# A change to a kernel

A Trainium2 kernel in raw Bass. Each change is traced through the code before it is run; then its result is given, and at the end why.

## The inputs

From the reference program:

~~~python
D_MODEL = 1024
BATCH = 1
SEQ = 2048
DEPTH = 2
N_MIXERS = 2
N_GLA = (DEPTH + 1) // 2
N_POOL = DEPTH // 2
GLA_HEADS = 4
GLA_KD = D_MODEL // 2
GLA_VD = D_MODEL
GLA_DK = GLA_KD // GLA_HEADS
GLA_DV = GLA_VD // GLA_HEADS
GLA_GATE_RANK = 16
GLA_GATE_NORMALIZER = 16.0
GLA_CHUNK = 64
GLA_IN = 2 * GLA_KD + 2 * GLA_VD + GLA_GATE_RANK
POOL_EXPAND = 2
POOL_WIDTH = POOL_EXPAND * D_MODEL
POOL_WINDOWS = (2, 4, 8, 16)
POOL_GROUPS = len(POOL_WINDOWS)
POOL_GW = POOL_WIDTH // POOL_GROUPS
DEEPNORM_ALPHA = (2.0 * DEPTH) ** 0.25
DEEPNORM_BETA = (8.0 * DEPTH) ** -0.25
LN_EPS = 1e-5
RMS_EPS = 1e-6
kernel_name = "gla_pool_interleaved_deepnorm"
_drawn_inputs = setup_inputs
def setup_inputs(seed: int = 0) -> dict:
    key = jax.random.key(seed)
    ks = jax.random.split(key, 16)
    f32 = jnp.float32
    nrm = lambda k, s, sc: (jax.random.normal(k, s, f32) * sc)
    return {
        "x": jax.random.normal(ks[0], (BATCH, SEQ, D_MODEL), f32),
        "gla_w_in": nrm(ks[1], (N_GLA, D_MODEL, GLA_IN), D_MODEL ** -0.5),
        "gla_w_gk": nrm(ks[2], (N_GLA, GLA_GATE_RANK, GLA_KD), GLA_GATE_RANK ** -0.5),
        "gla_b_gk": nrm(ks[3], (N_GLA, GLA_KD), 0.02),
        "gla_norm_w": 1.0 + nrm(ks[4], (N_GLA, GLA_DV), 0.02),
        "gla_w_out": nrm(ks[5], (N_GLA, GLA_VD, D_MODEL), GLA_VD ** -0.5 * DEEPNORM_BETA),
        "pool_w_in": nrm(ks[6], (N_POOL, D_MODEL, 2 * POOL_WIDTH), D_MODEL ** -0.5),
        "pool_w_grp": nrm(ks[7], (N_POOL, POOL_GROUPS, POOL_GW, POOL_GW), POOL_GW ** -0.5),
        "pool_b_grp": nrm(ks[8], (N_POOL, POOL_GROUPS, POOL_GW), 0.02),
        "pool_scale": 1.0 + nrm(ks[9], (N_POOL, POOL_WIDTH), 0.02),
        "pool_w_out": nrm(ks[10], (N_POOL, POOL_WIDTH, D_MODEL), POOL_WIDTH ** -0.5 * DEEPNORM_BETA),
        "ln_g": 1.0 + nrm(ks[11], (DEPTH, D_MODEL), 0.02),
        "ln_b": nrm(ks[12], (DEPTH, D_MODEL), 0.02),
    }
def setup_inputs(seed=0):
    import zlib
    import numpy as np
    out = dict(_drawn_inputs(seed))
    spreads = {}
    factors = {'gla_b_gk': 8.0, 'gla_norm_w': 8.0, 'pool_b_grp': 8.0, 'pool_scale': 8.0}
    for name, (base, spread) in spreads.items():
        noise = np.random.default_rng([zlib.crc32(name.encode()), seed]).standard_normal(out[name].shape)
        drawn = base * np.exp(spread * noise) if base else spread * noise
        out[name] = __import__('jax').numpy.asarray(drawn.astype(out[name].dtype))
    for name, factor in factors.items():
        out[name] = (out[name] * factor).astype(out[name].dtype)
    return out
~~~

## The kernel

This version passes the check below. Parts that the changes do not touch are left out, as marked.

~~~python
import concourse.bass as bass
from concourse import mybir
from contextlib import ExitStack
F32 = mybir.dt.float32
F32R = mybir.dt.float32r
I32 = mybir.dt.int32
ALU = mybir.AluOpType
ACT = mybir.ActivationFunctionType
ds = bass.ds
P = 128
SEQ = 2048
D = 1024
KT = D // P
HEADS = 4
DK = 128
DV = 256
CHUNK = 64
GATE_RANK = 16
GATE_NORMALIZER = 16.0
NT = SEQ // P
BLK = 512
NB = SEQ // BLK
KD = HEADS * DK
VD = HEADS * DV
# ... lines 25 to 29 left out
MT = POOL_W // P
# ... lines 31 to 35 left out
DMA = 16
class Program:
    V_RAW, V_PREFETCHED = 4, 2
    ROWS, ROWS_PREFETCHED = 4, 4
# ... lines 40 to 42 left out
    def __init__(self, nc, ctx, a):
        self.nc, self.at, self.a = nc, SBUF_START, a
        sems = lambda name, n: [ctx.enter_context(nc.semaphore(f"{name}{i}")) for i in range(n)]
        self.ps = ctx.enter_context(nc.psum_tensor("banks", [P, 8, BLK], F32))
        scratch = lambda name, shape: nc.dram_tensor(name, shape, F32).ap()
        self.w_fused = scratch("w_fused", [MT, P, KT, P])
        self.q_tiles, self.k_tiles, self.kn_tiles = (scratch(n, [NT, P, KD]) for n in ("q_tiles", "k_tiles", "kn_tiles"))
        self.v_tiles, self.g_tiles = (scratch(n, [NT, P, VD]) for n in ("v_tiles", "g_tiles"))
# ... lines 51 to 57 stand in the diff
        self.decay = self.place("decay", [P, HEADS, SEQ // CHUNK])
        self.b_gk = self.place("b_gk", [P, HEADS])
        self.norm_w = self.place("norm_w", [P, DV // P])
        self.b_grp = self.place("b_grp", [P, MT])
        self.scale = self.place("scale", [P, MT])
# ... lines 63 to 66 left out
        self.ln_at = self.at
        self.x_hi = self.place("x_hi", [P, KT, SEQ], F32R)
        self.x_lo = self.place("x_lo", [P, KT, SEQ], F32R)
        self.stream_at = self.at
        self.v_raw_at = SBUF_END - self.V_RAW * BLK * 4
        self.at = self.v_raw_at
# ... lines 73 to 75 left out
        self.rows_at = SBUF_END - self.ROWS * D * 4
        self.at = self.rows_at
        self.rows = [self.place(f"rows{s}", [P, D]) for s in range(self.ROWS)]
        self.rows_loaded = sems("rows_loaded", self.ROWS)
        self.at = self.rows_at
        self.out_raw = [self.place(f"out_raw{s}", [P, D]) for s in range(self.ROWS)]
        self.out_raw_loaded = sems("out_raw_loaded", self.ROWS)
        self.mix_raw_at = self.rows_at - 2 * KT * P * 4
        self.at = self.mix_raw_at
        self.mix_raw = [self.place(f"mix_raw{s}", [P, KT, P]) for s in range(2)]
        self.mix_loaded = sems("mix_loaded", 2)
        self.out_m_at = self.mix_raw_at - self.BT * 4
        self.at = self.out_m_at
        self.m_raw0 = self.place("m_raw0", [P, self.BT])
        self.m_loaded = sems("m_loaded", self.M_RAW)
    def place(self, name, shape, dtype=F32):
        size = 4
        for n in shape[1:]:
            size *= n
        t = self.nc.alloc_sbuf_tensor_at(name, shape, dtype, offset=self.at)
        self.at += (size + 31) // 32 * 32
        return t
    def prefetch_values(self, sp):
        w_src = self.a["gla_w_in"][0].rearrange("(k p) c -> p k c", p=P)
        for k in range(self.V_PREFETCHED):
            sp.dma_start(self.v_raw[k][:], w_src[:, k, 2 * KD:2 * KD + BLK]).then_inc(self.v_loaded[k], DMA)
# ... lines 102 to 106 left out
    def prefetch_mix(self, sp):
        for t in range(self.ROWS_PREFETCHED):
            sp.dma_start(self.rows[t][:], self.x1[t * P:(t + 1) * P, :]).then_inc(self.rows_loaded[t], DMA)
# ... lines 110 to 120 left out
def split_product(nc, out, a_hi, a_lo, b_hi, b_lo, first, last):
    nc.tensor.matmul(out, a_hi, b_hi, start=first, stop=False, skip_group_check=True)
    nc.tensor.matmul(out, a_hi, b_lo, start=False, stop=False, skip_group_check=True)
    return nc.tensor.matmul(out, a_lo, b_hi, start=False, stop=last, skip_group_check=True)
def prepare(nc, p, a):
    IN, ROWS = 4, 2
    p.at = p.stream_at
# ... lines 128 to 132 left out
    t_lo = [p.place(f"p_t_lo{s}", [P, GT, P], F32R) for s in range(2)]
    out = [p.place(f"p_out{s}", [P, GW]) for s in range(2)]
    rows = [p.place(f"p_rows{s}", [P, D]) for s in range(ROWS)]
    with ExitStack() as phase:
        sem = lambda name: phase.enter_context(nc.semaphore("p_" + name))
        in_loaded = [sem(f"in_loaded{s}") for s in range(IN)]
        rows_loaded = [sem(f"rows_loaded{s}") for s in range(ROWS)]
        stored = [sem(f"stored{s}") for s in range(2)]
        (grp_loaded, g_hi, g_lo, turned, hi, lo, multiplied, copied, x_turned, x_hi, x_lo, cleared, ones_in,
         ident_in, masked, columns) = (
            sem(n) for n in ("grp_loaded", "g_hi", "g_lo", "turned", "hi", "lo", "multiplied", "copied", "x_turned",
                             "x_hi", "x_lo", "cleared", "ones_in", "ident_in", "masked", "columns"))
        src_in = a["pool_w_in"][0].rearrange("(k p) c -> k p c", p=P)
        src_grp = a["pool_w_grp"][0].rearrange("g (k p) c -> p g k c", p=P)
        turned_ps = [p.ps[:, s, :] for s in range(2)]
        out_ps = [p.ps[:, 2 + s, :] for s in range(2)]
        x_ps = [p.ps[:, 4 + 2 * s:6 + 2 * s, :].rearrange("p b (k t) -> p (b k) t", t=P) for s in range(2)]
        PAIR = 2 * KT
        XT = PAIR // 2
        GRP_AT = (0, KT // 2)
        with nc.Block() as block:
            @block.sync
            def _(sp):
                with sp.Fori(0, GROUPS // 2) as pair:
                    for i in range(PAIR):
                        s, k, n = i // KT, i % KT, pair * PAIR + i
                        if i % 2 == 0:
                            for j in (i, i + 1):
                                sp.wait_ge(turned, pair * PAIR + j + 1)
                                sp.dma_start(w_in[j % IN][:], src_in[j % KT, :, ds((pair * 2 + j // KT) * GW, GW)]
                                             ).then_inc(in_loaded[j % IN], DMA)
                        if i in GRP_AT:
                            g = pair * 2 + GRP_AT.index(i)
                            sp.wait_ge(g_lo, g)
                            sp.dma_start(w_grp[:], src_grp[:, ds(g, 1), :, :].rearrange("p o k c -> p (o k) c")
                                         ).then_inc(grp_loaded, DMA)
                        if i % 2 == 1:
                            t = i // 2
                            sp.wait_ge(x_turned, pair * XT + t + 1)
                            sp.dma_start(rows[t % ROWS][:], a["x"][0][ds((pair * XT + t) * P, P), :]
                                         ).then_inc(rows_loaded[t % ROWS], DMA)
                with nc.allow_non_contiguous_dma(reason="small parameter vectors as columns"):
                    for dst, src in ((p.b_gk, a["gla_b_gk"][0].rearrange("(h d) -> d h", d=P)),
                                     (p.norm_w, a["gla_norm_w"][0].rearrange("(j d) -> d j", d=P)),
                                     (p.b_grp, a["pool_b_grp"][0].rearrange("g (m d) -> d (g m)", d=P)),
                                     (p.scale, a["pool_scale"][0].rearrange("(m d) -> d m", d=P))):
                        sp.dma_start(dst[:], src).then_inc(columns, DMA)
                p.prefetch_values(sp)
                sp.wait_ge(columns, 4 * DMA)
                for s in range(2):
                    sp.wait_ge(stored[s], DMA * GROUPS * KT // 2)
            @block.gpsimd
            def _(pool):
                nc.gpsimd.memset(p.ident[:], 0.0).then_inc(cleared, 1)
                pool.wait_ge(cleared, 1)
                nc.gpsimd.affine_select(out=p.ident[:], in_=p.ident[:], compare_op=ALU.not_equal, fill=1.0,
                                        base=0, pattern=[[-1, P]], channel_multiplier=1).then_inc(ident_in, 1)
                nc.gpsimd.memset(p.mask[:], 1.0).then_inc(cleared, 1)
                pool.wait_ge(cleared, 2)
                nc.gpsimd.affine_select(out=p.mask[:], in_=p.mask[:], compare_op=ALU.is_ge, fill=0.0,
                                        base=0, pattern=[[0, HEADS], [1, P]], channel_multiplier=-1
                                        ).then_inc(masked, 1)
                pool.wait_ge(masked, 1)
                late = p.mask[:, :, CHUNK:P]
                nc.gpsimd.affine_select(out=late, in_=late, compare_op=ALU.is_ge, fill=0.0,
                                        base=-CHUNK, pattern=[[0, HEADS], [0, CHUNK]], channel_multiplier=1)
            @block.tensor
            def _(pe):
                pe.sem_inc(turned, IN)
                pe.sem_inc(x_turned, ROWS)
                def turn(pair, i):
                    s = i // KT
                    pe.wait_ge(in_loaded[i % IN], (pair * (PAIR // IN) + i // IN + 1) * DMA)
                    pe.wait_ge(lo, pair * PAIR + max(i - 1, 0))
                    for c in range(GT):
                        last = nc.tensor.transpose(turned_ps[i % 2][:, c * P:(c + 1) * P],
                                                   w_in[i % IN][:, c * P:(c + 1) * P], p.ident[:])
                    last.then_inc(turned, 1)
                def turn_x(pair, t):
                    pe.wait_ge(rows_loaded[t % ROWS], (pair * (XT // ROWS) + t // ROWS + 1) * DMA)
                    pe.wait_ge(x_lo, pair * XT + max(t - 1, 0))
                    for k in range(KT):
                        last = nc.tensor.transpose(x_ps[t % 2][:, k, :], rows[t % ROWS][:, k * P:(k + 1) * P],
                                                   p.ident[:])
                    last.then_inc(x_turned, 1)
                pe.wait_ge(ident_in, 1)
                with pe.Fori(0, GROUPS // 2) as pair:
                    turn(pair, 0)
                    for i in range(PAIR):
                        if i + 1 < PAIR:
                            turn(pair, i + 1)
                        if i % 2 == 1:
                            turn_x(pair, i // 2)
                        s = i // KT
                        pe.wait_ge(lo, pair * PAIR + i + 1)
                        pe.wait_ge(g_lo, pair * 2 + s + 1)
                        pe.wait_ge(copied, pair * PAIR + max(i - 1, 0))
                        for c in range(GT):
                            last = split_product(nc, out_ps[i % 2], t_hi[i % 2][:, c, :], t_lo[i % 2][:, c, :],
                                                 grp_hi[s][:, c, :], grp_lo[s][:, c, :], c == 0, c == GT - 1)
                        last.then_inc(multiplied, 1)
            @block.scalar
            def _(act):
                def copy_out(pair, i):
                    n = pair * PAIR + i
                    act.wait_ge(multiplied, n + 1)
                    act.wait_ge(stored[i % 2], (pair * KT + i // 2) * DMA)
                    nc.scalar.activation(out[i % 2][:], out_ps[i % 2], ACT.Copy).then_inc(copied, 1)
                    act.wait_ge(copied, n + 1)
                    act.dma_start(p.w_fused[ds((pair * 2 + i // KT) * GT, GT), :, i % KT, :].rearrange("m p c -> p m c"),
                                  out[i % 2][:].rearrange("p (m c) -> p m c", c=P)).then_inc(stored[i % 2], DMA)
                with act.Fori(0, GROUPS // 2) as pair:
                    for i in range(PAIR):
                        s, n = i // KT, pair * PAIR + i
                        if i in GRP_AT:
                            g = GRP_AT.index(i)
                            act.wait_ge(grp_loaded, (pair * 2 + g + 1) * DMA)
                            act.wait_ge(multiplied, pair * PAIR)
                            nc.scalar.activation(grp_hi[g][:], w_grp[:], ACT.Copy).then_inc(g_hi, 1)
                        act.wait_ge(turned, IN + n + 1)
                        act.wait_ge(multiplied, pair * PAIR + max(i - 1, 0))
                        nc.scalar.activation(t_hi[i % 2][:].rearrange("p c d -> p (c d)"), turned_ps[i % 2],
                                             ACT.Copy).then_inc(hi, 1)
                        if i % 2 == 0 and i > 0:
                            t = pair * XT + i // 2 - 1
                            act.wait_ge(x_turned, ROWS + t + 1)
                            nc.scalar.activation(p.x_hi[:, :, ds(t * P, P)], x_ps[(i // 2 - 1) % 2], ACT.Copy
                                                 ).then_inc(x_hi, 1)
                        if i >= 1:
                            copy_out(pair, i - 1)
                    t = pair * XT + XT - 1
                    act.wait_ge(x_turned, ROWS + t + 1)
                    nc.scalar.activation(p.x_hi[:, :, ds(t * P, P)], x_ps[(XT - 1) % 2], ACT.Copy).then_inc(x_hi, 1)
# ... lines 266 to 272 stand in the diff
                nc.vector.memset(p.correct[:], 1.0).then_inc(ones_in, 1)
                dve.wait_ge(ones_in, 2)
                nc.vector.memset(p.keep[:].rearrange("p (c s) -> p c s", s=CHUNK)[:, :, 0:1], 0.0)
                for g, w in enumerate(WINDOWS):
                    for t in range(w - 1):
                        nc.vector.memset(p.correct[:, g, t:t + 1], w / (t + 1.0))
                def split_x(pair, t):
                    n = pair * XT + t
                    dve.wait_ge(x_hi, n + 1)
                    nc.vector.tensor_tensor(p.x_lo[:, :, ds(n * P, P)], x_ps[t % 2],
                                            p.x_hi[:, :, ds(n * P, P)].bitcast(F32), ALU.subtract).then_inc(x_lo, 1)
                with dve.Fori(0, GROUPS // 2) as pair:
                    for i in range(PAIR):
                        s, n = i // KT, pair * PAIR + i
                        if i in GRP_AT:
                            g = GRP_AT.index(i)
                            dve.wait_ge(g_hi, pair * 2 + g + 1)
                            nc.vector.tensor_tensor(grp_lo[g][:], w_grp[:], grp_hi[g][:].bitcast(F32),
                                                    ALU.subtract).then_inc(g_lo, 1)
                        dve.wait_ge(hi, n + 1)
                        nc.vector.tensor_tensor(t_lo[i % 2][:].rearrange("p c d -> p (c d)"), turned_ps[i % 2],
                                                t_hi[i % 2][:].rearrange("p c d -> p (c d)").bitcast(F32),
                                                ALU.subtract).then_inc(lo, 1)
# ... lines 296 to 298 left out
def project(nc, p, a):
    HALVES, V_OUT, BANKS = 2, 4, 4
    p.at = p.stream_at
    v_hi = p.place("v_hi", [P, KT, BLK], F32R)
    v_lo = p.place("v_lo", [P, KT, BLK], F32R)
    v_out = [p.place(f"v_out{s}", [P, BLK]) for s in range(V_OUT)]
    v_raw = p.v_raw
    raw = [p.place(f"h_raw{s}", [P, KT, P]) for s in range(2)]
# ... lines 307 to 312 left out
    p.at = early_at
    kn_out = [p.place(f"h_kn_out{s}", [P, BLK]) for s in range(2)]
    p.at = p.v_raw_at
    k_out = [p.place(f"h_k_out{s}", [P, BLK]) for s in range(2)]
    g_out = [p.place(f"h_g_out{s}", [P, BLK]) for s in range(2)]
    p.at = p.stream_at
# ... lines 319 to 323 left out
    p.at = early_at + 2 * BLK * 4
    q_out = [p.place(f"h_q_out{s}", [P, BLK]) for s in range(2)]
    assert p.at <= p.v_raw_at
    p.at = sums_at
    sums = p.place("h_sums", [P, SEQ])
    w_hi, w_lo = [w_hi0, w_hi1], [w_lo0, w_lo1]
    phase = ExitStack()
    sem = lambda name: phase.enter_context(nc.semaphore("h_" + name))
# ... lines 332 to 341 left out
    q_stored, k_stored, kn_stored, g_stored = ([sem(f"{n}_stored{s}") for s in range(2)] for n in ("q", "k", "kn", "g"))
# ... lines 343 to 347 left out
    with phase, nc.Block() as block:
# ... lines 349 to 459 left out
        def _(act):
# ... lines 461 to 491 left out
            def head(h, last):
# ... lines 493 to 506 left out
                nc.scalar.activation(p.decay[:, ds(h, 1), :].rearrange("p o c -> p (o c)"), chunk_end[:], ACT.Exp,
                                     scale=1.0 / GATE_NORMALIZER).then_inc(exps_ready, 1)
# ... lines 509 to 520 left out
                for n in range(NB):
                    act.wait_ge(turned, h * NB + n + 1)
                    act.wait_ge(kn_stored[n % 2], (h * 2 + n // 2) * DMA)
                    nc.scalar.activation(kn_out[n % 2][:], p.ps[:, NB + n, :], ACT.Copy).then_inc(kn_copied, 1)
# ... lines 525 to 530 left out
        def _(dve):
            nc.vector.memset(rank_w[:].bitcast(F32), 0.0).then_inc(zeroed, 1)
            for n in range(HALVES * KT):
                dve.wait_ge(v_hi_done, n + 1)
                nc.vector.tensor_tensor(v_lo[:, n % KT, :], v_raw[n % p.V_RAW][:], v_hi[:, n % KT, :].bitcast(F32),
                                        ALU.subtract).then_inc(v_lo_done, 1)
            dve.wait_ge(rank_hi, 1)
            nc.vector.tensor_tensor(rank_w[:, :, GATE_RANK:2 * GATE_RANK], rank_raw[:],
                                    rank_w[:, :, 0:GATE_RANK].bitcast(F32), ALU.subtract).then_inc(rank_lo, 1)
            def part(w, s):
                dve.wait_ge(hi, w + 1)
                nc.vector.tensor_tensor(w_lo[s][:], raw[s][:], w_hi[s][:].bitcast(F32), ALU.subtract).then_inc(lo, 1)
            def head(h, last):
                dve.wait_ge(abs_done, h + 1)
                dve.wait_ge(qk_done, h * 8)
                dve.wait_ge(turned, h * NB)
# ... lines 547 to 549 left out
                nc.vector.tensor_tensor(e_k[:], e_k[:], e_q[:], ALU.subtract).then_inc(chain, 1)
# ... lines 551 to 561 left out
                nc.vector.tensor_tensor(by_chunk, chunk_end[:].unsqueeze(2).to_broadcast([P, SEQ // CHUNK, CHUNK]),
                                        by_chunk, ALU.subtract).then_inc(chain, 1)
                for n in range(NB):
                    dve.wait_ge(tiles_mm, h * 4 * NB + n + 1)
                    dve.wait_ge(q_stored[n % 2], (h * 2 + n // 2) * DMA)
                    nc.vector.scalar_tensor_tensor(out=q_out[n % 2][:], in0=p.ps[:, n, :], scalar=float(DK) ** -0.5,
                                                   in1=e_q[:, n * BLK:(n + 1) * BLK], op0=ALU.mult, op1=ALU.mult
# ... lines 569 to 571 left out
                for n in range(NB):
                    cols = slice(n * BLK, (n + 1) * BLK)
                    dve.wait_ge(tiles_mm, (h * 4 + 1) * NB + n + 1)
                    dve.wait_ge(k_stored[n % 2], (h * 2 + n // 2) * DMA)
                    nc.vector.tensor_tensor(k_out[n % 2][:], p.ps[:, n, :], e_k[:, cols], ALU.mult)
                    nc.vector.tensor_tensor(sums[:, cols], p.ps[:, n, :], sums[:, cols], ALU.mult).then_inc(qk_done, 1)
                part(h * 4 + 3, 1)
                def gate(j, n):
                    dve.wait_ge(silu, h * 8 + (j - 2) * NB + n + 1)
                    nc.vector.tensor_scalar(g_out[n % 2][:], g_out[n % 2][:], p.norm_w[:, j - 2:j - 1], None,
                                            ALU.mult).then_inc(g_done, 1)
# ... lines 583 to 588 left out
            dve.wait_ge(hi, 1)
            nc.vector.tensor_tensor(w_lo[0][:], raw[0][:], w_hi[0][:].bitcast(F32), ALU.subtract).then_inc(lo, 1)
            for s in range(V_OUT):
                dve.wait_ge(v_stored[s], HALVES * NT // V_OUT * DMA)
            with dve.Fori(0, HEADS - 1) as h:
                head(h, False)
            head(HEADS - 1, True)
def attend_and_norm(nc, p, a):
    p.at = p.ln_at
    ln_g = p.place("a_ln_g", [P, D])
    ln_b = p.place("a_ln_b", [P, D])
    w_hi = p.place("a_w_hi", [P, KT, D], F32R)
    w_lo = p.place("a_w_lo", [P, KT, D], F32R)
    q, k, kn, scores = ([p.place(f"a_{n}{s}", [P, KD]) for s in range(2)] for n in ("q", "k", "kn", "scores"))
# ... lines 603 to 610 stand in the diff
    o_lo = [p.place(f"a_o_lo{s}", [P, KT, P], F32R) for s in range(2)]
    res = p.place("a_res", [P, D])
# ... lines 613 to 621 stand in the diff
    ln_loaded, summed_squares = sem("ln_loaded"), sem("summed_squares")
    raw_loaded = [sem(f"raw_loaded{s}") for s in range(RAW)]
# ... lines 624 to 635 stand in the diff
    kv_ps = p.ps[:, 3:5, :].rearrange("p b c -> p (b c)")
    sum_ps = p.ps[:, 5, :]
    y_ps = [p.ps[:, 6 + half, :] for half in range(2)]
    LAG, TAIL = 2, 3
    def run(engine, step):
        for t in range(TAIL + 1):
            step(t, t % 2, min(t, TAIL), t // 2)
        with engine.Fori((TAIL + 1) // 2, NT // 2) as pair:
            for s in range(2):
                step(pair * 2 + s, s, TAIL, pair)
        for t in range(NT, NT + TAIL):
            step(t, t % 2, TAIL, t // 2)
    def has(t, lag, behind):
        return lag >= behind and not (isinstance(t, int) and t - behind >= NT)
    with phase, nc.Block() as block:
        @block.sync
        def _(sp):
            def load(t, s):
                for dst, src in ((q, p.q_tiles), (k, p.k_tiles), (kn, p.kn_tiles), (v, p.v_tiles)):
                    sp.dma_start(dst[s][:], src[ds(t, 1), :, :].rearrange("o p c -> (o p) c")).then_inc(in_loaded[s], DMA)
# ... lines 656 to 659 left out
            def load_w(kt):
                if kt >= RAW:
                    sp.wait_ge(w_lo_done, kt - RAW + 1)
                sp.dma_start(raw[kt % RAW][:], w_src[:, kt, :]).then_inc(raw_loaded[kt % RAW], DMA)
            load(0, 0)
            load(1, 1)
            for kt in range(RAW):
                load_w(kt)
            load_g(0, 0)
            load_g(1, 1)
            load_x(0, 0)
            load_x(1, 1)
            for ln, src in ((ln_g, a["ln_g"]), (ln_b, a["ln_b"])):
                sp.dma_start(ln[:], src[0:1, :].to_broadcast([P, D])).then_inc(ln_loaded, DMA)
            for kt in range(RAW, KT):
                load_w(kt)
            def step(t, s, lag):
                static = isinstance(t, int)
                if lag >= 1 and not (static and t + 1 >= NT):
                    sp.wait_ge(gated_done, t)
                    load_g(t + 1, 1 - s)
                if has(t, lag, TAIL):
                    sp.wait_ge(out_done, t - TAIL + 1)
                    sp.dma_start(p.x1[ds((t - TAIL) * P, P), :], out[1 - s][:]).then_inc(out_stored[1 - s], DMA)
                if lag >= LAG and not (static and t >= NT):
                    sp.wait_ge(y_read, (t - LAG) * 2 + 2)
                    load_x(t, s)
                if not (static and t + 2 >= NT):
                    sp.wait_ge(o_mm, t + 1)
                    load(t + 2, s)
            for t in range(TAIL + 1):
                step(t, t % 2, min(t, TAIL))
            with sp.Fori((TAIL + 1) // 2, NT // 2 - 1) as pair:
                for s in range(2):
                    step(pair * 2 + s, s, TAIL)
            for t in range(NT - 2, NT + TAIL):
# ... lines 696 to 701 stand in the diff
            for s in range(2):
                sp.wait_ge(out_stored[s], NT // 2 * DMA)
        @block.tensor
        def _(pe):
            def y_half(t, s, half):
                u = t - LAG
                if half == 0:
                    pe.wait_ge(o_lo_done, u + 1)
                    pe.wait_ge(w_lo_done, KT)
                    pe.wait_ge(y_read, u * 2)
                for kt in range(KT):
                    last = split_product(nc, y_ps[half], o_hi[s][:, kt, :], o_lo[s][:, kt, :],
                                         w_hi[:, kt, half * BLK:(half + 1) * BLK],
                                         w_lo[:, kt, half * BLK:(half + 1) * BLK], kt == 0, kt == KT - 1)
                last.then_inc(y_mm, 1)
# ... lines 717 to 724 stand in the diff
                for j in range(4 * b, 4 * b + 4):
                    cols = slice(j * P + c * CHUNK, j * P + (c + 1) * CHUNK)
                    h = j // 2
                    last = nc.tensor.matmul(o_ps[:, cols], st[:, j * P:(j + 1) * P],
                                            q[s][:, h * DK + c * CHUNK:h * DK + (c + 1) * CHUNK],
                                            start=False, stop=last_group, skip_group_check=True)
                return last
            def step(t, s, lag, pair):
                attends = not (isinstance(t, int) and t >= NT)
                if attends:
                    pe.wait_ge(in_loaded[s], (pair + 1) * (4 * DMA))
                    pe.wait_ge(masked, t)
                    for h in range(HEADS):
                        last = nc.tensor.matmul(score_ps[:, h * P:(h + 1) * P], k[s][:, h * P:(h + 1) * P],
# ... lines 739 to 749 stand in the diff
                    pe.wait_ge(masked, t + 1)
                    pe.wait_ge(zeroed, 1)
                    pe.wait_ge(o_read, t)
                    for b in range(2):
# ... lines 754 to 761 left out
                if has(t, lag, LAG):
                    y_half(t, s, 1)
                if attends:
                    inter(s, 1, 0, True)
                    inter(s, 1, 1, True).then_inc(o_mm, 1)
            run(pe, step)
# ... lines 768 to 774 stand in the diff
                    act.wait_ge(o_read, u)
                    nc.scalar.activation(rms[:].rearrange("p h c -> p (h c)"), sum_ps, ACT.Ln,
                                         bias=p.eps_rms[:]).then_inc(rms_mid, 1)
                    act.wait_ge(rms_mid, t)
                    nc.scalar.activation(rms[:], rms[:], ACT.Exp, scale=-0.5).then_inc(rms_done, 1)
                    act.wait_ge(gated_done, t)
                    if lag >= TAIL:
# ... lines 782 to 792 stand in the diff
                    u = t - LAG
                    act.wait_ge(moments_done, u + 1)
                    act.wait_ge(normed, u)
                    nc.scalar.activation(rstd[:], moments[:, 1:2], ACT.Ln, bias=p.eps_ln[:]).then_inc(rstd_mid, 1)
                    act.wait_ge(rstd_mid, u + 1)
                    nc.scalar.activation(rstd[:], rstd[:], ACT.Exp, scale=-0.5).then_inc(rstd_done, 1)
            run(act, step)
        @block.vector
        def _(dve):
# ... lines 802 to 805 left out
            def advance(t, s, c):
                now, then = state[(2 * s + c) % STATES], state[(2 * s + c + 1) % STATES]
                dve.wait_ge(kv_mm, t * 2 + c + 1)
                dve.wait_ge(states, t * 2 + c)
                for h in range(HEADS):
                    cols = slice(h * DV, (h + 1) * DV)
                    last = nc.vector.scalar_tensor_tensor(
                        out=then[:, cols], in0=now[:, cols], scalar=p.decay[:, h, ds(t * 2 + c, 1)],
                        in1=kv_ps[:, cols], op0=ALU.mult, op1=ALU.add)
                last.then_inc(states, 1)
            def gate(t, s, pair):
                by_head = lambda ap: ap.rearrange("p (h j c) -> p h j c", j=2, c=P)
                dve.wait_ge(rms_done, t)
                dve.wait_ge(o_lo_done, t - 1)
                nc.vector.tensor_tensor(by_head(gated[:]), by_head(o_ps),
                                        rms[:].unsqueeze(2).to_broadcast([P, HEADS, 2, P]), ALU.mult
                                        ).then_inc(o_read, 1)
                dve.wait_ge(o_read, t)
                dve.wait_ge(g_loaded[1 - s], (pair + s) * DMA)
# ... lines 825 to 841 stand in the diff
                    cols = slice(half * BLK, (half + 1) * BLK)
                    dve.wait_ge(y_mm, u * 2 + half + 1)
                    nc.vector.scalar_tensor_tensor(out=res[:, cols], in0=x[s][:, cols], scalar=ALPHA,
                                                   in1=y_ps[half], op0=ALU.mult, op1=ALU.add).then_inc(y_read, 1)
                    dve.wait_ge(y_read, u * 2 + half + 1)
                    nc.vector.bn_stats(stats[:, half, :], res[:, cols]).then_inc(stats_done, 1)
# ... lines 848 to 853 stand in the diff
                    two = square[:].rearrange("p (h j c) -> p h j c", j=2, c=P)
                    nc.vector.tensor_tensor(square_sum[:].rearrange("p (h c) -> p h c", c=P), two[:, :, 0, :],
                                            two[:, :, 1, :], ALU.add).then_inc(summed_squares, 1)
                if has(t, lag, 0):
                    dve.wait_ge(scored, t + 1)
# ... lines 859 to 883 stand in the diff
def pool_mix(nc, p, a):
    p.at = p.stream_at
    w_hi = [p.place(f"m_w_hi{s}", [P, KT, P], F32R) for s in range(2)]
    w_lo = [p.place(f"m_w_lo{s}", [P, KT, P], F32R) for s in range(2)]
    h_in, win_a, win_b = (p.place(f"m_{n}", [P, PAD + SEQ]) for n in ("h", "win_a", "win_b"))
    z = p.place("m_z", [P, SEQ])
    assert p.at <= p.out_m_at
    raw, rows, loaded, rows_loaded, ROWS = p.mix_raw, p.rows, p.mix_loaded, p.rows_loaded, p.ROWS
    phase = ExitStack()
    sem = lambda name: phase.enter_context(nc.semaphore("m_" + name))
    stored, hi, lo, h_mm, z_mm, h_copied, silu, chain, pooled, mixed, x_turned, x_hi, x_lo = (
        sem(n) for n in ("stored", "hi", "lo", "h_mm", "z_mm", "h_copied", "silu", "chain", "pooled", "mixed",
                         "x_turned", "x_hi", "x_lo"))
# ... lines 897 to 899 left out
    REUSED_FROM = 12
    def x_banks(t):
        first = t % 2 * NB + (0 if t >= REUSED_FROM else 2)
        return p.ps[:, first:first + 2, :].rearrange("p b (k t) -> p (b k) t", t=P)
    def x_part(x, t):
        return x[:, :, t * P:(t + 1) * P]
    with phase, nc.Block() as block:
        @block.sync
        def _(sp):
            for t in range(p.ROWS_PREFETCHED, NT):
                if t >= ROWS:
                    sp.wait_ge(x_turned, t - ROWS + 1)
                sp.dma_start(rows[t % ROWS][:], p.x1[t * P:(t + 1) * P, :]).then_inc(rows_loaded[t % ROWS], DMA)
            with sp.Fori(1, MT) as m:
                sp.wait_ge(lo, m * 2)
# ... lines 915 to 917 left out
            sp.wait_ge(x_turned, NT)
# ... lines 919 to 924 left out
        def _(pe):
# ... lines 926 to 931 left out
            for what, n in FIRST:
                if what == "x":
# ... lines 934 to 936 left out
                    elif n >= 2:
                        pe.wait_ge(x_lo, n - 1)
# ... lines 939 to 941 left out
                    last.then_inc(x_turned, 1)
                else:
                    s = "hz".index(what)
                    pe.wait_ge(lo, s + 1)
                    pe.wait_ge(x_lo, (n + 1) * NB)
                    product(s, n)
            with pe.Fori(1, MT) as m:
                for s, free in ((0, h_copied), (1, silu)):
                    pe.wait_ge(lo, m * 2 + s + 1)
# ... lines 951 to 954 left out
        def _(act):
            def part(s, m):
                act.wait_ge(loaded[s], (m + 1) * DMA)
                nc.scalar.activation(w_hi[s][:], raw[s][:], ACT.Copy).then_inc(hi, 1)
# ... lines 959 to 993 left out
        def _(dve):
# ... lines 995 to 1001 left out
            base = 1
# ... lines 1003 to 1044 left out
def pool_out_and_norm(nc, p, a, out_dram):
    TB = 2
# ... lines 1047 to 1049 left out
    p.at = p.ln_at
    ln_g = p.place("o_ln_g", [P, D])
    ln_b = p.place("o_ln_b", [P, D])
    w_hi = p.place("o_w_hi", [P, MT, D], F32R)
    w_lo = p.place("o_w_lo", [P, MT, D], F32R)
# ... lines 1055 to 1058 left out
    res = [[p.place(f"o_res{b}{i}", [P, D]) for i in range(TB)] for b in range(2)]
    stats = [p.place(f"o_stats{i}", [P, 2, 6]) for i in range(TB)]
    moments = [p.place(f"o_moments{i}", [P, 2]) for i in range(TB)]
    rstd = [p.place(f"o_rstd{i}", [P, 1]) for i in range(TB)]
    assert p.at <= p.out_m_at
    raw, raw_loaded, RAW, m_loaded = p.out_raw, p.out_raw_loaded, p.ROWS, p.m_loaded
    phase = ExitStack()
    sem = lambda name: phase.enter_context(nc.semaphore("o_" + name))
    ln_loaded = sem("ln_loaded")
# ... lines 1068 to 1070 left out
     scaled, out_done) = (
        sem(n) for n in ("w_hi_done", "w_lo_done", "hi", "lo", "step_mm", "y_mm", "y_read", "stats_done",
                         "moments_done", "rstd_mid", "rstd_done", "normed", "scaled", "out_done"))
# ... lines 1074 to 1256 left out
~~~

## The check

Each version is built for the chip and then run in the instruction-level simulator with its race detector on. The run must end, and the outputs must be finite and agree with the reference within bounds. A version can fail by a data race, a semaphore race, a deadlock, NaN or inf, wrong values, a read of memory that it has not written, or a refusal by the build. The simulator fills memory that was never written with NaN and refuses most reads of bytes that still belong to an earlier tile.

## Change 1, to the kernel above

~~~diff
--- before.py
+++ after.py
@@ -51,7 +51,7 @@
         self.x1 = scratch("x1", [SEQ, D])
         self.mixed = scratch("mixed", [MT, P, SEQ])
         self.ident = self.place("ident", [P, P])
-        self.mean_w = self.place("mean_w", [P, P])
+        self.mean_w = self.place("mean_w", [P, P], F32R)
         self.mask = self.place("mask", [P, HEADS, P])
         self.keep = self.place("keep", [P, BLK])
         self.correct = self.place("correct", [P, GROUPS, PAD])
@@ -266,7 +266,7 @@
                     copy_out(pair, PAIR - 1)
             @block.vector
             def _(dve):
-                nc.vector.memset(p.mean_w[:], 1.0 / DV)
+                nc.vector.memset(p.mean_w[:].bitcast(F32), 1.0 / DV)
                 nc.vector.memset(p.eps_rms[:], RMS_EPS)
                 nc.vector.memset(p.eps_ln[:], LN_EPS)
                 nc.vector.memset(p.keep[:], 1.0).then_inc(ones_in, 1)
@@ -603,8 +603,14 @@
     v, g, x = ([p.place(f"a_{n}{s}", [P, D]) for s in range(2)] for n in ("v", "g", "x"))
     STATES = 4
     state = [p.place(f"a_state{s}", [P, VD]) for s in range(STATES)]
+    kn_hi, kn_lo = ([p.place(f"a_kn_{n}{s}", [P, KD], F32R) for s in range(2)] for n in ("hi", "lo"))
+    square_at = p.at
     square = p.place("a_square", [P, VD])
     square_sum = p.place("a_square_sum", [P, KD])
+    sum_at = p.at
+    p.at = square_at
+    sum_hi, sum_lo = p.place("a_sum_hi", [P, KD], F32R), p.place("a_sum_lo", [P, KD], F32R)
+    p.at = sum_at
     rms = p.place("a_rms", [P, HEADS, P])
     gated = p.place("a_gated", [P, VD])
     o_hi = [p.place(f"a_o_hi{s}", [P, KT, P], F32R) for s in range(2)]
@@ -613,9 +619,12 @@
     stats = p.place("a_stats", [P, 2, 6])
     moments = p.place("a_moments", [P, 2])
     rstd = p.place("a_rstd", [P, 1])
+    shift = p.place("a_shift", [P, 1])
     out = [p.place(f"a_out{s}", [P, D]) for s in range(2)]
     assert p.at <= p.mix_raw_at
-    p.at, RAW = p.rows_at, 4
+    p.at, RAW = p.mix_raw_at, 2
+    v_hi0, v_lo0, v_hi1, v_lo1 = (p.place(f"a_v_{n}", [P, VD], F32R) for n in ("hi0", "lo0", "hi1", "lo1"))
+    v_hi, v_lo = [v_hi0, v_hi1], [v_lo0, v_lo1]
     raw = [p.place(f"a_raw{s}", [P, D]) for s in range(RAW)]
     phase = ExitStack()
     sem = lambda name: phase.enter_context(nc.semaphore("a_" + name))
@@ -624,12 +633,13 @@
     in_loaded, g_loaded, x_loaded, out_stored = (
         [sem(f"{n}{s}") for s in range(2)] for n in ("in_loaded", "g_loaded", "x_loaded", "out_stored"))
     (w_hi_done, w_lo_done, zeroed, scored, masked, kv_mm, states, o_mm, squared, summed, rms_mid, rms_done, o_read,
-     gated_done, o_hi_done, o_lo_done, y_mm, y_read, stats_done, moments_done, rstd_mid, rstd_done, normed,
-     scaled, out_done) = (
+     gated_done, o_hi_done, o_lo_done, y_mm, y_read, stats_done, moments_done, rstd_mid, rstd_done, shifted, normed,
+     scaled, out_done, kv_hi_done, kv_lo_done, sum_hi_done, sum_lo_done) = (
         sem(n) for n in (
             "w_hi_done", "w_lo_done", "zeroed", "scored", "masked", "kv_mm", "states", "o_mm", "squared", "summed",
             "rms_mid", "rms_done", "o_read", "gated_done", "o_hi_done", "o_lo_done", "y_mm", "y_read", "stats_done",
-            "moments_done", "rstd_mid", "rstd_done", "normed", "scaled", "out_done"))
+            "moments_done", "rstd_mid", "rstd_done", "shifted", "normed", "scaled", "out_done", "kv_hi_done",
+            "kv_lo_done", "sum_hi_done", "sum_lo_done"))
     w_src = a["gla_w_out"][0].rearrange("(k p) c -> p k c", p=P)
     score_ps = p.ps[:, 0, :]
     o_ps = p.ps[:, 1:3, :].rearrange("p b c -> p (b c)")
@@ -696,6 +706,7 @@
                 step(t, t % 2, TAIL)
                 if t == NT:
                     sp.wait_ge(w_lo_done, KT)
+                    sp.wait_ge(o_mm, NT)
                     for i in range(2):
                         sp.wait_ge(out_stored[i], p.ROWS_PREFETCHED // 2 * DMA)
                     p.prefetch_mix(sp)
@@ -717,8 +728,9 @@
             def kv(s, c):
                 rows = slice(c * CHUNK, (c + 1) * CHUNK)
                 for h in range(HEADS):
-                    last = nc.tensor.matmul(kv_ps[:, h * DV:(h + 1) * DV], kn[s][rows, h * DK:(h + 1) * DK],
-                                            v[s][rows, h * DV:(h + 1) * DV], start=True, stop=True)
+                    keys, values = slice(h * DK, (h + 1) * DK), slice(h * DV, (h + 1) * DV)
+                    last = split_product(nc, kv_ps[:, values], kn_hi[s][rows, keys], kn_lo[s][rows, keys],
+                                         v_hi[s][rows, values], v_lo[s][rows, values], True, True)
                 last.then_inc(kv_mm, 1)
             def inter(s, c, b, last_group):
                 st = state[(2 * s + c) % STATES]
@@ -739,11 +751,13 @@
                                                 q[s][:, h * P:(h + 1) * P], start=True, stop=True)
                     last.then_inc(scored, 1)
                     pe.wait_ge(states, t * 2)
+                    pe.wait_ge(kv_lo_done, t + 1)
                     kv(s, 0)
                 if has(t, lag, 1):
-                    pe.wait_ge(summed_squares, t)
+                    pe.wait_ge(sum_lo_done, t)
                     pe.wait_ge(rms_mid, t - 1)
-                    nc.tensor.matmul(sum_ps, p.mean_w[:], square_sum[:], start=True, stop=True).then_inc(summed, 1)
+                    nc.tensor.matmul(sum_ps, p.mean_w[:], sum_hi[:], start=True, stop=False)
+                    nc.tensor.matmul(sum_ps, p.mean_w[:], sum_lo[:], start=False, stop=True).then_inc(summed, 1)
                 if has(t, lag, LAG):
                     y_half(t, s, 0)
                 if attends:
@@ -768,7 +782,25 @@
         @block.scalar
         def _(act):
             nc.scalar.preload_act_table_set("natural_log_exp_and_others")
+            def kv_parts(t, s, pair, lag):
+                act.wait_ge(in_loaded[s], (pair + 1) * (4 * DMA))
+                if lag >= 2:
+                    act.wait_ge(kv_mm, (t - 1) * 2)
+                nc.scalar.activation(kn_hi[s][:], kn[s][:], ACT.Copy).then_inc(kv_hi_done, 1)
+                nc.scalar.activation(v_hi[s][:], v[s][:], ACT.Copy).then_inc(kv_hi_done, 1)
+            def norm_scale(t, s, pair):
+                u = t - TAIL
+                act.wait_ge(shifted, u + 1)
+                act.wait_ge(out_stored[1 - s], (pair + s - 2) * DMA)
+                nc.scalar.activation(out[1 - s][:], res[:], ACT.Identity, scale=rstd[:, 0:1], bias=shift[:, 0:1]
+                                     ).then_inc(normed, 1)
+            kv_parts(0, 0, 0, 0)
             def step(t, s, lag, pair):
+                if has(t, lag, 1):
+                    act.wait_ge(summed_squares, t)
+                    nc.scalar.activation(sum_hi[:], square_sum[:], ACT.Copy).then_inc(sum_hi_done, 1)
+                if has(t, lag, TAIL):
+                    norm_scale(t, s, pair)
                 if has(t, lag, 1):
                     u = t - 1
                     act.wait_ge(summed, t)
@@ -782,11 +814,13 @@
                         act.wait_ge(y_mm, t * 2 - 4)
                     nc.scalar.activation(o_hi[1 - s][:].rearrange("p k c -> p (k c)"), gated[:], ACT.Copy
                                          ).then_inc(o_hi_done, 1)
+                if not (isinstance(t, int) and t + 1 >= NT):
+                    kv_parts(t + 1, 1 - s, pair + s, lag + 1)
                 if has(t, lag, 0):
                     act.wait_ge(o_mm, t + 1)
                     nc.scalar.activation(square[:], o_ps, ACT.Square).then_inc(squared, 1)
-                if isinstance(t, int) and t in (0, 1):
-                    for kt in range(t * RAW, (t + 1) * RAW):
+                if isinstance(t, int) and t < LAG:
+                    for kt in range(t * KT // LAG, (t + 1) * KT // LAG):
                         act.wait_ge(raw_loaded[kt % RAW], (kt // RAW + 1) * DMA)
                         nc.scalar.activation(w_hi[:, kt, :], raw[kt % RAW][:], ACT.Copy).then_inc(w_hi_done, 1)
                 if has(t, lag, LAG):
@@ -825,17 +859,13 @@
                 nc.vector.tensor_tensor(gated[:], gated[:], g[1 - s][:], ALU.mult).then_inc(gated_done, 1)
             def norm_end(t, s, pair):
                 u = t - TAIL
-                dve.wait_ge(rstd_done, u + 1)
-                dve.wait_ge(moments_done, u + 1)
-                dve.wait_ge(out_stored[1 - s], (pair + s - 2) * DMA)
-                nc.vector.tensor_scalar(out[1 - s][:], res[:], moments[:, 0:1], rstd[:, 0:1], ALU.subtract, ALU.mult
-                                        ).then_inc(normed, 1)
                 dve.wait_ge(normed, u + 1)
                 nc.vector.tensor_tensor(out[1 - s][:], out[1 - s][:], ln_g[:], ALU.mult).then_inc(scaled, 1)
                 dve.wait_ge(scaled, u + 1)
                 nc.vector.tensor_tensor(out[1 - s][:], out[1 - s][:], ln_b[:], ALU.add).then_inc(out_done, 1)
             def residual(t, s, pair):
                 u = t - LAG
+                dve.wait_ge(ln_loaded, 2 * DMA)
                 dve.wait_ge(x_loaded[s], pair * DMA)
                 dve.wait_ge(normed, u)
                 for half in range(2):
@@ -848,6 +878,24 @@
                 dve.wait_ge(stats_done, u * 2 + 2)
                 nc.vector.memset(p.stats_carrier[:], 0.0)
                 nc.vector.bn_aggr(moments[:], stats[:].rearrange("p a b -> p (a b)")).then_inc(moments_done, 1)
+            def kv_parts(t, s):
+                for i, (raw_rows, hi, lo) in enumerate(((kn, kn_hi, kn_lo), (v, v_hi, v_lo))):
+                    dve.wait_ge(kv_hi_done, t * 2 + i + 1)
+                    last = nc.vector.tensor_tensor(lo[s][:], raw_rows[s][:], hi[s][:].bitcast(F32), ALU.subtract)
+                last.then_inc(kv_lo_done, 1)
+            def w_parts(t, first, end):
+                if isinstance(t, int) and t < LAG:
+                    for kt in range(t * KT // LAG + first, t * KT // LAG + end):
+                        dve.wait_ge(w_hi_done, kt + 1)
+                        nc.vector.tensor_tensor(w_lo[:, kt, :], raw[kt % RAW][:], w_hi[:, kt, :].bitcast(F32),
+                                                ALU.subtract).then_inc(w_lo_done, 1)
+            def norm_shift(t):
+                u = t - TAIL
+                dve.wait_ge(rstd_done, u + 1)
+                dve.wait_ge(moments_done, u + 1)
+                nc.vector.scalar_tensor_tensor(out=shift[:], in0=moments[:, 0:1], scalar=-1.0, in1=rstd[:, 0:1],
+                                               op0=ALU.mult, op1=ALU.mult).then_inc(shifted, 1)
+            kv_parts(0, 0)
             def step(t, s, lag, pair):
                 if has(t, lag, 1):
                     dve.wait_ge(squared, t)
@@ -859,25 +907,30 @@
                     nc.vector.memset(p.score_carrier[:], 0.0)
                     nc.vector.copy_predicated(scores[s][:], p.mask[:].rearrange("p h c -> p (h c)").bitcast(I32),
                                               score_ps).then_inc(masked, 1)
+                if has(t, lag, 1):
+                    dve.wait_ge(sum_hi_done, t)
+                    nc.vector.tensor_tensor(sum_lo[:], square_sum[:], sum_hi[:].bitcast(F32), ALU.subtract
+                                            ).then_inc(sum_lo_done, 1)
+                if has(t, lag, TAIL):
+                    norm_shift(t)
+                if has(t, lag, 0):
                     advance(t, s, 0)
                 if has(t, lag, 1):
                     gate(t, s, pair)
+                w_parts(t, 0, 2)
                 if has(t, lag, TAIL):
                     norm_end(t, s, pair)
-                if has(t, lag, 0):
-                    advance(t, s, 1)
                 if has(t, lag, 1):
                     dve.wait_ge(o_hi_done, t)
                     dve.wait_ge(gated_done, t)
                     nc.vector.tensor_tensor(o_lo[1 - s][:].rearrange("p k c -> p (k c)"), gated[:],
                                             o_hi[1 - s][:].rearrange("p k c -> p (k c)").bitcast(F32), ALU.subtract
                                             ).then_inc(o_lo_done, 1)
-                if isinstance(t, int) and t in (0, 1):
-                    for kt in range(t * RAW, (t + 1) * RAW):
-                        dve.wait_ge(w_hi_done, kt + 1)
-                        nc.vector.tensor_tensor(w_lo[:, kt, :], raw[kt % RAW][:], w_hi[:, kt, :].bitcast(F32),
-                                                ALU.subtract).then_inc(w_lo_done, 1)
-                    dve.wait_ge(ln_loaded, 2 * DMA)
+                if not (isinstance(t, int) and t + 1 >= NT):
+                    kv_parts(t + 1, 1 - s)
+                if has(t, lag, 0):
+                    advance(t, s, 1)
+                w_parts(t, 2, 4)
                 if has(t, lag, LAG):
                     residual(t, s, pair)
             run(dve, step)
~~~

### Trace

1. Hunks in order.
- `mean_w` becomes F32R, and its memset goes through a bitcast.
- New `kn_hi`/`kn_lo`. `sum_hi`/`sum_lo` are laid over `square`.
- New `shift`. `v_hi0`..`v_lo1` and two `raw` slots start at `mix_raw_at`, and RAW goes from 4 to 2.
- New semaphores `shifted`, `kv_hi_done`, `kv_lo_done`, `sum_hi_done`, `sum_lo_done`.
- SP waits `o_mm >= NT` before `prefetch_mix`.
- PE `kv` becomes `split_product` into banks 3-4, and the mean becomes two matmuls into bank 5.
- ACT gains `kv_parts`, `norm_scale` and the `sum_hi` copy. The eight w_out pieces are split as `t * KT // LAG`.
- DVE loses the normalising `tensor_scalar`. It gains `kv_parts`, `w_parts`, `norm_shift` and the `sum_lo` subtract, and `advance(t, s, 1)` moves later.

2. Does the `mean_w` memset write what PE reads? `p.mean_w[:].bitcast(F32)` fills the same 512 bytes per partition with 1/256, a power of two that survives any rounding. The reader names the same tensor. Both operands of the two mean matmuls are F32R. Closed.

3. Space at the top of the region. `rows_at` is END - 16384 and `mix_raw_at` is 8192 lower, which leaves 24576 bytes. Four v parts of 4096 plus two raw slots of 4096 make 24576, an exact fit. Below `mix_raw_at`, the growth is 8192 for the kn parts and 32 for `shift`. SBUF_START, SBUF_END and some constants are in omitted lines, so that total cannot be formed.

4. `sum_hi`/`sum_lo` over `square`: 2048 + 2048 = 4096, the size of `square`. Can ACT write `sum_hi` while DVE still reads `square`? ACT first waits `summed_squares >= t`, carried by that DVE read. Can ACT write the next `square` while PE reads the sums? In the same ACT step `act.wait_ge(summed, t)` comes first, and `summed` sits on the second mean matmul. DVE reads `square_sum` for `sum_lo` after `sum_hi_done >= t`, which itself follows `summed_squares`. No hazard at this alias.

5. PE `kv` accumulation. For each head: start=True, then two adds. Two heads of 256 columns share a bank. The Trainium skill's PSUM page says `first_mm` clears the bits of the whole bank and quadrant but leaves the data. Head 0 has finished its three matmuls before head 1 starts, so nothing is lost.

6. Reuse of the kv parts. For tile t+1, ACT waits `kv_mm >= t * 2`, which covers every kv matmul of tile t-1, the last user of that slot. DVE writes the lo parts after `kv_hi_done`, behind that same wait. PE waits `kv_lo_done >= t + 1` before `kv(s, 0)`. Loads into `kn[s]` and `v[s]` wait for `o_mm`, which follows `kv_lo_done` through PE, so both readers are covered.

7. Do the new waits in ACT's first steps resolve against SP's order? SP issues, in order: load(0), load(1), load_w(0), load_w(1), the g, x and ln loads, load_w(2) to load_w(7), and only then step(0), which holds load(2, 0). With RAW = 2, `sp.wait_ge(w_lo_done, kt - RAW + 1)` needs:
- load_w(2): 1
- load_w(3): 2
- load_w(4): 3
- load_w(5): 4
- load_w(6): 5
- load_w(7): 6

8. Step 0. `kv_parts(0,0,0,0)` on ACT needs `in_loaded[0] >= 64`, which load(0) gives. `kv_parts(1, 1, 0, 1)` needs `in_loaded[1] >= 64`, given by load(1). DVE runs `advance(0, 0, 0)`, so `states` reaches 1 and PE's `inter` for chunk 1 has its state. Lines 754-761 are left out, but nothing printed blocks `o_mm` 1. ACT then squares and splits kt 0..3. DVE's `w_parts(0, 0, 2)` releases load_w(2) and load_w(3), then `w_parts(0, 2, 4)` brings `w_lo_done` to 4. SP passes load_w(4) and load_w(5) and stands at load_w(6), waiting for `w_lo_done >= 5`.

9. Step 1 on ACT, t = 1, s = 1, pair = 0. The order is: the `sum_hi` copy, `rms`, `o_hi`, then `kv_parts(t + 1, 1 - s, pair + s, lag + 1)` = `kv_parts(2, 0, 1, 2)`. Its first line is `act.wait_ge(in_loaded[s], (pair + 1) * (4 * DMA))`, so `in_loaded[0] >= 128`. load(0) gave 64, and the other 64 come only from load(2, 0) in SP's step(0). The w_hi copies for kt 4..7 stand after this call in the same ACT step, behind the square.

10. Can anything else raise `w_lo_done` to 5? Only DVE's `w_parts` increments it, and kt = 4 there needs `dve.wait_ge(w_hi_done, 5)`. ACT's step 0 gave 4, and the fifth is the kt = 4 copy in ACT's step 1, behind `kv_parts(2, ...)`. The ring is:
- SP at load_w(6) waits on DVE's `w_lo_done` 5.
- DVE waits on ACT's `w_hi_done` 5.
- ACT waits on `in_loaded[0]` 128.
- `in_loaded[0]` needs SP past load_w(7).

No schedule changes this, since each member is program order on one queue.

Was this ring present with RAW = 4? There load_w(7) needed `w_lo_done` 4, which step 0 supplies, and ACT had no wait on `in_loaded`. Both ingredients are new.

11. The last trip, separately. `run` uses `engine.Fori((TAIL + 1) // 2, NT // 2)`, so pair = 2..7 and t = 4..15 is never a Python int there. The guard `not (isinstance(t, int) and t + 1 >= NT)` is therefore true at t = 15. ACT would call `kv_parts(16, 0, 8, 4)` and wait for `in_loaded[0] >= 9 * 64 = 576`. Slot 0 gets tiles 0, 2, ..., 14: eight loads, 512 in all, because SP's dynamic loop ends at `NT // 2 - 1` and its static tail skips t + 2 >= NT. That is a second, independent endless wait. DVE's `kv_parts(16, 0)` would likewise wait `kv_hi_done >= 33` against 32.

12. Remaining places.
- `norm_scale` writes `out[1 - s]` after `shifted >= u + 1` and the `out_stored` wait moved over from DVE. `shift` = -mean * rstd is written by `norm_shift` with the increment attached, so Identity gives (res - mean) * rstd.
- The pre-`prefetch_mix` wait `o_mm >= NT` covers the last PE reads of the v parts, since matmuls complete in order.

Neither adds an earlier fault.

13. Weighing. The ring of steps 7 to 10 holds on every schedule and is met at tile 1, before the over-long trip at t = 15. The unformed space total is the only rival, since a build refusal would come sooner, but no printed line shows it exceeded. The forecast is a hang: SP, DVE and ACT waiting on each other during the w_out split.

Verdict before the run: it deadlocks (chance of passing: 2 in 100).

### Result

The version deadlocked.

~~~text
DeadlockException: Deadlock detected!
simulate(): machine quiescent with 7 timeline(s) still parked — deadlock:
  Core 0: DVE waits for ACT, ACT waits for SP, SP waits for DVE.
  The program has branches, so an instruction said to be still to come may never run.
  Core 0: DVE is stuck at I-4633 (TensorTensor, kernel.py:890): a_w_hi_done (Sem194) is 4 and must be >= 5. ACT I-4407 (Activation, kernel.py:825) would add 1, but comes 4 instructions after I-4401, where ACT is stuck; 3 more instructions would add to it.
  Core 0: ACT is stuck at I-4401 (EventSemaphore, just before kernel.py:789): a_in_loaded0 (Sem186) is 64 and must be >= 128. SP I-3493 (DMACopy, kernel.py:665) would add 16, but comes 2 instructions after I-3489, where SP is stuck; 11 more instructions would add to it.
  Core 0: SP is stuck at I-3489 (DMACopy, kernel.py:673): a_w_lo_done (Sem195) is 4 and must be >= 5. DVE I-4633 (TensorTensor, kernel.py:890) would add 1, but DVE is stuck at it; 3 more instructions would add to it.
  Core 0: PL is stuck at I-5074 (EventSemaphore): barrier_Pool_Activation_PE_DVE_SP_gather (Sem96) is 0 and must be >= 4. ACT I-5065 (Drain, just before kernel.py:1011) would add 1, but comes 94 instructions after I-4401, where ACT is stuck; 11 more instructions would add to it.
  Core 0: PE is stuck at I-3774 (EventSemaphore, just before kernel.py:750): a_in_loaded0 (Sem186) is 64 and must be >= 128. SP I-3493 (DMACopy, kernel.py:665) would add 16, but comes 2 instructions after I-3489, where SP is stuck; 11 more instructions would add to it.
~~~

## Trying a fix

Steps 9 and 10 found this ring: SP's and DVE's `a_w_lo_done` and `a_w_hi_done` 4 against 5, and ACT's `a_in_loaded0` 64 against 128. The repair puts ACT's w_hi copies before `kv_parts`. Step 11's call at t = 15 must also be ended.

~~~diff
--- before.py
+++ after.py
@@ -651,8 +651,8 @@
         for t in range(TAIL + 1):
             step(t, t % 2, min(t, TAIL), t // 2)
-        with engine.Fori((TAIL + 1) // 2, NT // 2) as pair:
+        with engine.Fori((TAIL + 1) // 2, NT // 2 - 1) as pair:
             for s in range(2):
                 step(pair * 2 + s, s, TAIL, pair)
-        for t in range(NT, NT + TAIL):
+        for t in range(NT - 2, NT + TAIL):
             step(t, t % 2, TAIL, t // 2)
     def has(t, lag, behind):
@@ -815,4 +815,8 @@
                     nc.scalar.activation(o_hi[1 - s][:].rearrange("p k c -> p (k c)"), gated[:], ACT.Copy
                                          ).then_inc(o_hi_done, 1)
+                if isinstance(t, int) and t < LAG:
+                    for kt in range(t * KT // LAG, (t + 1) * KT // LAG):
+                        act.wait_ge(raw_loaded[kt % RAW], (kt // RAW + 1) * DMA)
+                        nc.scalar.activation(w_hi[:, kt, :], raw[kt % RAW][:], ACT.Copy).then_inc(w_hi_done, 1)
                 if not (isinstance(t, int) and t + 1 >= NT):
                     kv_parts(t + 1, 1 - s, pair + s, lag + 1)
@@ -820,8 +824,4 @@
                     act.wait_ge(o_mm, t + 1)
                     nc.scalar.activation(square[:], o_ps, ACT.Square).then_inc(squared, 1)
-                if isinstance(t, int) and t < LAG:
-                    for kt in range(t * KT // LAG, (t + 1) * KT // LAG):
-                        act.wait_ge(raw_loaded[kt % RAW], (kt // RAW + 1) * DMA)
-                        nc.scalar.activation(w_hi[:, kt, :], raw[kt % RAW][:], ACT.Copy).then_inc(w_hi_done, 1)
                 if has(t, lag, LAG):
                     u = t - LAG
~~~

In step 1, ACT copies pieces 4 and 5, and DVE's `w_parts(1, 0, 2)` then raises `w_lo_done` to 6. SP can load pieces 6 and 7 and reach `load(2, 0)` before ACT needs it. With t = 14 and 15 static, the guard skips `kv_parts(16, ...)`, and all trips are still made once. The remaining risk is a race or hang in left-out PE lines that the first ring hid, which weighs little. Chance of passing: 84 in 100.

The patched version stopped with an error in the simulator.

~~~text
RuntimeError: Attempt to update semaphore #141 o_scaled but uncleared and last updated by p_columns
~~~

### A second try, on top of the first

The first try held: its ring is gone and a hidden fault shows. `o_scaled` was given semaphore 141, which `p_columns` had left uncleared. Change 1 adds five names, while RAW 4 to 2 drops two, so the phase grew by three. The old message put `a_in_loaded0` at 186 and `a_w_hi_done` at 194, so 30 names end at 223. Likely the 256 numbers then run out at `scaled`, and the first one freed, 141, is reused; the omitted names prevent a full count. A repair has to take back three. Pairs raised in turn by one engine can share one: `sum_lo_done` into `summed_squares`, `shifted` into `moments_done`, and `rstd_mid` into `rstd_done`, each with odd and even counts. This keeps every ordering and leaves the other phases alone.

~~~diff
--- before.py
+++ after.py
@@ -634,11 +634,11 @@
         [sem(f"{n}{s}") for s in range(2)] for n in ("in_loaded", "g_loaded", "x_loaded", "out_stored"))
     (w_hi_done, w_lo_done, zeroed, scored, masked, kv_mm, states, o_mm, squared, summed, rms_mid, rms_done, o_read,
-     gated_done, o_hi_done, o_lo_done, y_mm, y_read, stats_done, moments_done, rstd_mid, rstd_done, shifted, normed,
-     scaled, out_done, kv_hi_done, kv_lo_done, sum_hi_done, sum_lo_done) = (
+     gated_done, o_hi_done, o_lo_done, y_mm, y_read, stats_done, moments_done, rstd_done, normed,
+     scaled, out_done, kv_hi_done, kv_lo_done, sum_hi_done) = (
         sem(n) for n in (
             "w_hi_done", "w_lo_done", "zeroed", "scored", "masked", "kv_mm", "states", "o_mm", "squared", "summed",
             "rms_mid", "rms_done", "o_read", "gated_done", "o_hi_done", "o_lo_done", "y_mm", "y_read", "stats_done",
-            "moments_done", "rstd_mid", "rstd_done", "shifted", "normed", "scaled", "out_done", "kv_hi_done",
-            "kv_lo_done", "sum_hi_done", "sum_lo_done"))
+            "moments_done", "rstd_done", "normed", "scaled", "out_done", "kv_hi_done",
+            "kv_lo_done", "sum_hi_done"))
     w_src = a["gla_w_out"][0].rearrange("(k p) c -> p k c", p=P)
     score_ps = p.ps[:, 0, :]
@@ -755,5 +755,5 @@
                     kv(s, 0)
                 if has(t, lag, 1):
-                    pe.wait_ge(sum_lo_done, t)
+                    pe.wait_ge(summed_squares, t * 2)
                     pe.wait_ge(rms_mid, t - 1)
                     nc.tensor.matmul(sum_ps, p.mean_w[:], sum_hi[:], start=True, stop=False)
@@ -791,5 +791,5 @@
             def norm_scale(t, s, pair):
                 u = t - TAIL
-                act.wait_ge(shifted, u + 1)
+                act.wait_ge(moments_done, u * 2 + 2)
                 act.wait_ge(out_stored[1 - s], (pair + s - 2) * DMA)
                 nc.scalar.activation(out[1 - s][:], res[:], ACT.Identity, scale=rstd[:, 0:1], bias=shift[:, 0:1]
@@ -798,5 +798,5 @@
             def step(t, s, lag, pair):
                 if has(t, lag, 1):
-                    act.wait_ge(summed_squares, t)
+                    act.wait_ge(summed_squares, t * 2 - 1)
                     nc.scalar.activation(sum_hi[:], square_sum[:], ACT.Copy).then_inc(sum_hi_done, 1)
                 if has(t, lag, TAIL):
@@ -826,8 +826,8 @@
                 if has(t, lag, LAG):
                     u = t - LAG
-                    act.wait_ge(moments_done, u + 1)
+                    act.wait_ge(moments_done, u * 2 + 1)
                     act.wait_ge(normed, u)
-                    nc.scalar.activation(rstd[:], moments[:, 1:2], ACT.Ln, bias=p.eps_ln[:]).then_inc(rstd_mid, 1)
-                    act.wait_ge(rstd_mid, u + 1)
+                    nc.scalar.activation(rstd[:], moments[:, 1:2], ACT.Ln, bias=p.eps_ln[:]).then_inc(rstd_done, 1)
+                    act.wait_ge(rstd_done, u * 2 + 1)
                     nc.scalar.activation(rstd[:], rstd[:], ACT.Exp, scale=-0.5).then_inc(rstd_done, 1)
             run(act, step)
@@ -892,8 +892,8 @@
             def norm_shift(t):
                 u = t - TAIL
-                dve.wait_ge(rstd_done, u + 1)
-                dve.wait_ge(moments_done, u + 1)
+                dve.wait_ge(rstd_done, u * 2 + 2)
+                dve.wait_ge(moments_done, u * 2 + 1)
                 nc.vector.scalar_tensor_tensor(out=shift[:], in0=moments[:, 0:1], scalar=-1.0, in1=rstd[:, 0:1],
-                                               op0=ALU.mult, op1=ALU.mult).then_inc(shifted, 1)
+                                               op0=ALU.mult, op1=ALU.mult).then_inc(moments_done, 1)
             kv_parts(0, 0)
             def step(t, s, lag, pair):
@@ -911,5 +911,5 @@
                     dve.wait_ge(sum_hi_done, t)
                     nc.vector.tensor_tensor(sum_lo[:], square_sum[:], sum_hi[:].bitcast(F32), ALU.subtract
-                                            ).then_inc(sum_lo_done, 1)
+                                            ).then_inc(summed_squares, 1)
                 if has(t, lag, TAIL):
                     norm_shift(t)
~~~

The phase again holds as many semaphores as before change 1, so `o_scaled` gets an unused number. DVE raises `summed_squares` to 2t - 1 and 2t in one step. Its moments and shift for tile u bring `moments_done` to 2u + 1 and 2u + 2, and ACT's `rstd_done` alternates likewise. The risks are a left-out user of a merged name and values not yet compared; both look small. Chance of passing: 88 in 100.

The patched version passed the check.

The run confirms that change 1 with both patches completes, with outputs in bounds; it was not run on a chip. The two patches cure the ring and the reuse of an uncleared semaphore. The 256-number account guessed at left-out names. "A repair has to take back three" is unproven: by that account only `scaled` and `out_done` were over. ACT's `kv_parts` for tiles 1 and 2 now stand behind four w_out copies.

## Why change 1 failed

The deciding rule comes from the code and the messages: each engine runs its own stream in program order, and a wait holds what follows it. RAW = 4 protected the earlier kernel: `load_w(7)` needed only 4, and its printed ACT code had no `in_loaded` wait.

The first try showed another fault, hidden behind the ring. A semaphore number that an earlier phase used and left uncleared may not be updated under a new name, so a name added in one phase can break a later one. The earlier kernel held three semaphores fewer in this phase. That the numbers ran out at `scaled` rests on left-out names, but the run with three fewer passed.

Step 11's trip is a third fault by the code. The guard `not (isinstance(t, int) and t + 1 >= NT)` is always true inside this `Fori`, so it can skip the call for tile 16 only where t = 15 is a Python int.

On a chip the ring would hang too, since the waits are real semaphore waits that nothing meets.

The trace in hindsight. The forecast of a hang was right, and steps 7 to 10 decided it: their recounted values match the message. Step 8 leaned on left-out PE lines, and the message bears it out, since ACT and DVE got past tile 0 and PE reached a wait of 128. The space doubt of steps 3 and 13 is settled: the program was built and simulated.

Step 11's second endless wait recounts correctly (576 against 512, and 33 against 32), but no run reached it. The patched version does not have it: its `Fori` ends at `NT // 2 - 1`, and t = 14 and 15 are Python ints, so the guard skips tile 16.

Step 1 listed the new semaphores, but the trace never counted them. That count bears on the fault which the first try laid bare.

To carry over. When a staging ring is cut to fewer slots and another engine gains a wait on a later load from the same DMA queue, compute the wait of every load queued ahead of that one. Check that its release does not stand behind the new wait. Count the semaphores that a change adds, over all phases of the program.
